# A change to a kernel

A Trainium2 kernel in raw Bass. Each change is traced through the code before it is run; then its result is given, and at the end why.

## The inputs

From the reference program:

~~~python
D_MODEL = 1024
BATCH = 1
SEQ = 256
DEPTH = 1
CHUNK = 64
EPS = 1e-6
GLA_HEADS = 4
GLA_DK = 128
GLA_DV = 128
GLA_LOWRANK = 16
GLA_TAU = 16.0
GLA_QK = GLA_HEADS * GLA_DK
GLA_V = GLA_HEADS * GLA_DV
SGU_GROUPS = 4
SGU_GROUP_DIM = 128
SGU_BLOCK = 128
SGU_W = SGU_GROUPS * SGU_GROUP_DIM
PEER_HEADS = 8
PEER_DKEY = 256
PEER_NKEYS = 128
PEER_TOPK = 16
PEER_EXPERTS = PEER_NKEYS * PEER_NKEYS
PEER_TOKEN_BLOCK = 128
IN_COLS = (GLA_QK, GLA_QK, GLA_V, GLA_V, GLA_LOWRANK, SGU_W, SGU_W, D_MODEL, D_MODEL)
IN_WIDTH = sum(IN_COLS)
GRID_W = 64
CTX_LEN = 256
RET_HEADS = 4
RET_DK = 256
RET_DV = 512
RET_CHUNK = 128
FOURIER_GROUPS = 4
FOURIER_DG = 256
D_FF = 2816
ROPE_BASE = 10000.0
N_MOD = 9
RET_QK = RET_HEADS * RET_DK
RET_V = RET_HEADS * RET_DV
FOURIER_W = FOURIER_GROUPS * FOURIER_DG
IN_COLS_2 = 2 * RET_QK + 2 * RET_V + FOURIER_W + 2 * D_MODEL
_drawn_inputs = setup_inputs
def setup_inputs(seed=0):
    out = dict(first_inputs(seed))
    for name, value in second_inputs(seed + 1).items():
        if name != "x":
            out[name + "_2"] = value
    return out
def setup_inputs(seed=0):
    import zlib
    import numpy as np
    out = dict(_drawn_inputs(seed))
    spreads = {}
    factors = {'gla_norm_g': 3.865,
     'sgu_ln_g': 6.014,
     'sgu_ln_b': 6.093,
     'sgu_b': 3.85,
     'final_g': 2.771,
     'c_ctx_2': 3.789,
     'b_ada_2': 3.154,
     'norm_ffn1_2': 8.0,
     'norm_mix_2': 8.0,
     'ret_gn_w_2': 25.823,
     'norm_ffn2_2': 31.095,
     'norm_final_2': 8.103}
    for name, (base, spread) in spreads.items():
        noise = np.random.default_rng([zlib.crc32(name.encode()), seed]).standard_normal(out[name].shape)
        drawn = base * np.exp(spread * noise) if base else spread * noise
        out[name] = __import__('jax').numpy.asarray(drawn.astype(out[name].dtype))
    for name, factor in factors.items():
        out[name] = (out[name] * factor).astype(out[name].dtype)
    return out
~~~

## The kernel

This version passes the check below. Parts that the changes do not touch are left out, as marked.

~~~python
import concourse.bass as bass
from concourse import mybir
from contextlib import ExitStack
F32 = mybir.dt.float32
F32R = mybir.dt.float32r
U32 = mybir.dt.uint32
ACT = mybir.ActivationFunctionType
ALU = mybir.AluOpType
AXX = mybir.AxisListType.X
P = 128
D = 1024
KB = D // P
T = 256
# ... lines 14 to 43 left out
C0, _n = {}, 0
for _name, _count in ORDER:
    C0[_name] = _n
    _n += _count
NCH = _n
COLS = {}
_n = 0
for _name, _count in [("norm1", 8), ("norm2", 8), ("final", 8), ("gla", 4), ("ffn1", 8), ("mix", 8),
                      ("ffn2", 8), ("last", 8), ("gn", 16), ("bada", MODB)]:
# ... lines 53 to 58 stand in the diff
    def __init__(self, eng, sem, spacer=None):
        self.eng, self.sem, self.spacer, self.n, self.it, self.per = eng, sem, spacer, 0, None, 0
    def link(self, ins):
        self.n += 1
        ins.then_inc(self.sem, 1)
        self.eng.wait_ge(self.sem, at(self.n, self.per, self.it))
# ... lines 65 to 67 left out
        self.it, self.per, self.start = it, per, self.n
# ... lines 69 to 71 left out
        self.it, self.per = None, 0
# ... lines 73 to 78 left out
def build(nc, a, out):
    ctx = ExitStack()
    with ctx:
# ... lines 82 to 84 left out
        def sb(name, shape, offset=None, dt=F32):
# ... lines 86 to 95 left out
        H = sb("H", [P, KB, T])
        XH = sb("XH", [P, KB, T], dt=F32R)
        XL = sb("XL", [P, KB, T], dt=F32R)
        AH = sb("AH", [P, 2, T], dt=F32R)
        AL = sb("AL", [P, 2, T], dt=F32R)
        REG = place[0]
        G = sb("G", [P, NKEYS, T])
        CL = sb("CL", [P, NCOLS])
# ... lines 104 to 106 left out
        ONES = sb("ONES", [P, P])
        ZR = sb("ZR", [P, P])
        EPSC = sb("EPSC", [P, 1])
# ... lines 110 to 117 left out
        WA2 = sb("WA2", [17, 512])
# ... lines 119 to 126 left out
        TMP8 = sb("TMP8", [P, KB, T])
        RMS = sb("RMS", [P, T])
        UM = sb("UM", [P, P])
# ... lines 130 to 146 left out
        SC = sb("SC", [P, 16, TT, NKEYS], REG)
# ... lines 148 to 171 left out
        HX = sb("HX", [P, KB, 2 * T], 57344)
# ... lines 173 to 179 left out
        TMP16 = sb("TMP16", [P, KB, 2 * T], R2)
        RMS5 = sb("RMS5", [P, 2 * T])
# ... lines 182 to 212 left out
        ps = ctx.enter_context(nc.psum_tensor("ps", [P, 8, 512], F32))
        def col(name, k):
            return CL[:, COLS[name] + k:COLS[name] + k + 1]
        XH2_8 = XH2[:, 0:KB * T].rearrange("p (k t) -> p k t", k=KB)
        XL2_8 = XL2[:, 0:KB * T].rearrange("p (k t) -> p k t", k=KB)
        XH2_16 = XH2[:, :].rearrange("p (k t) -> p k t", k=KB)
        XL2_16 = XL2[:, :].rearrange("p (k t) -> p k t", k=KB)
# ... lines 220 to 223 left out
        ring_evac = s["ring_evac"]
# ... lines 225 to 228 left out
        U_BRANCH = U_FEAT + 28
        U_WOUT = U_BRANCH + 8
        U_WQ = U_WOUT + 8
        U_GATES = U_WQ + 16
        U_PROJ = U_GATES + 16
        U_WOUT2 = U_PROJ + 8
        U_END = U_WOUT2 + 8
        block = ctx.enter_context(nc.Block())
        @block.sync
        def _(sp):
# ... lines 239 to 247 stand in the diff
                sp.dma_start(dst, a[name]).then_inc(s["const_landed"], 16)
            with sp.Fori(0, 18) as it:
                for j in range(4):
                    sp.wait_ge(lo_ready, at(j + 1, 4, it))
                    load(j, it * 4 + (j + 4))
            sp.wait_ge(lo_ready, 73)
            load(0, 76)
            with sp.Fori(0, MODB // 4) as it:
                for j in range(4):
                    sp.wait_ge(chunk_done, at(74 + j, 4, it))
                    load((77 + j) % 4, it * 4 + (77 + j))
            with sp.Fori(0, (NCH - 149) // 4) as it:
# ... lines 260 to 266 stand in the diff
        def _(pool):
# ... lines 268 to 274 stand in the diff
            pool.wait_ge(s["iota_ready"], 1)
            pool.wait_ge(chunk_done, ADA)
            pool.iota(IOTA[:, :], [[1, P]], 0, 0, allow_small_or_imprecise_dtypes=True).then_inc(s["iota_ready"], 1)
            pool.wait_ge(s["iota_ready"], 2)
            with pool.Fori(0, T // 16) as it:
                for q in range(2):
                    pool.wait_ge(s["oi_ready"], at(q + 1, 2, it))
                    pool.tensor_tensor(OI[:, q, :, :], OI[:, q, :, :],
                                       SLT[:, 2, bass.ds(it * 16 + 8 * q, 8)].unsqueeze(2).to_broadcast([P, 8, P]),
                                       ALU.mult).then_inc(s["gi_ready"], 1)
# ... lines 285 to 291 stand in the diff
            pool.dma_start(ROPE[:, :, :], a["rope"]).then_inc(s["tables_landed"], 16)
# ... lines 293 to 296 left out
        def _(act):
            step = Tally(act, s["act_step"])
            def split_hi(c, it=None, n=0):
                slot = c % 4
                act.wait_ge(landed[slot], at(16 * (c // 4 + 1), 4 * n, it))
# ... lines 302 to 327 stand in the diff
                split_hi(c + 2)
                if c in (4, 8, 12):
                    n = c // 4 - 1
                    act.wait_ge(chunk_done, c + 1)
                    act.activation((KT, VT, SV)[n][:, :, :], ps[:, 4 + 2 * (n % 2):6 + 2 * (n % 2), :],
                                   (ACT.Copy, ACT.Copy, ACT.Gelu_apprx_tanh)[n]).then_inc(s["tok_ready"], 1)
            with act.Fori(0, 7) as it:
                for j in range(4):
                    split_hi(C0["feat"] + j + 2, it, 4)
                    act.wait_ge(chunk_done, at(C0["feat"] + j + 1, 4, it))
                    act.activation(PROJ[:, bass.ds(it * 4 + j, 1), :], ps[:, (U_FEAT + j) % 4, 0:T].unsqueeze(1),
                                   ACT.Copy).then_inc(ring_evac, 1)
# ... lines 340 to 342 left out
            act.activation(LG1[:, :, :], LG1[:, :, :], ACT.Ln, bias=ONES[:, 0:1]).then_inc(s["ln_ready"], 1)
# ... lines 344 to 347 left out
            act.wait_ge(ring_evac, U_BRANCH)
# ... lines 349 to 352 left out
            act.activation(MV[:, :, 1:2], MV[:, :, 1:2], ACT.Sqrt, bias=EPSC[:, 0:1]).then_inc(s["sgu_std"], 1)
            act.wait_ge(s["o_ready"], 1)
            o_ps = ps[:, 4:6, :].rearrange("p b (h t) -> p (b h) t", t=T)
            act.activation(OG[:, :, :], o_ps, ACT.Copy, scale=float(P) ** -0.5).then_inc(s["og_ready"], 1)
            act.activation(SQ2[:, :, :], o_ps, ACT.Square, scale=float(P) ** -0.5).then_inc(s["og_sq"], 1)
            act.wait_ge(s["og_sum"], 1)
            act.activation(RMS2[:, :, :], ps[:, 6:8, :].rearrange("p b (h t) -> p (b h) t", t=T), ACT.Sqrt,
                           bias=EPSC[:, 0:1], scale=1.0 / P).then_inc(s["og_rms"], 1)
            act.wait_ge(s["ya_ready"], 1)
            act.activation(XH[:, 0:4, :], OG[:, :, :], ACT.Copy).then_inc(s["y_hi"], 1)
            act.wait_ge(s["yb_ready"], 1)
            act.activation(XH[:, 4:8, :], PROJ[:, 8:12, :], ACT.Copy).then_inc(s["y_hi"], 1)
# ... lines 365 to 368 left out
            act.activation(MH[:, :, :], MG[:, :, :], ACT.Copy).then_inc(s["m_hi"], 1)
# ... lines 370 to 377 stand in the diff
                act.activation(QT[:, j, :], ps[:, (U_WQ + j) % 4, 0:T], ACT.Copy).then_inc(ring_evac, 1)
            def scores(i, j, it):
                act.wait_ge(s["scores_ready"], at(j + 5, 4, it) if it is not None else i + 5)
                dst = SC[:, bass.ds(it * 4 + j, 1), :, :] if it is not None else SC[:, i:i + 1, :, :]
                act.activation(dst, ps[:, 4 + j, 0:2 * P].rearrange("p (o a k) -> p o a k", o=1, a=TT),
                               ACT.Copy).then_inc(s["sc_ready"], 1)
            act.sem_inc(s["sc_ready"], 4)
            with act.Fori(0, 3) as it:
                for j in range(4):
                    split_hi(C0["wq"] + j + 2, it, 4)
                    query(C0["wq"] + j, j, it)
# ... lines 389 to 391 left out
            for j in range(4):
# ... lines 393 to 397 left out
                act.activation(QT[:, j, :], ps[:, (U_WQ + j) % 4, 0:T], ACT.Copy).then_inc(ring_evac, 1)
# ... lines 399 to 404 left out
            act.activation(LGD[:, 2, :], LGD[:, 1, :], ACT.Ln, bias=ONES[:, 0:1]).then_inc(s["lgd_ready"], 1)
            act.sem_inc(s["mrow_ready"], 2)
            with act.Fori(0, MODB // 8) as it:
                for q in range(2):
                    act.wait_ge(chunk_done, at(ADA + 4 * q + 4, 8, it))
                    act.activation(MROW[0:2, bass.ds(it * 1024 + 512 * q, 512)], ps[0:2, 6 + q, :],
                                   ACT.Copy).then_inc(s["mrow_ready"], 1)
# ... lines 412 to 415 left out
            act.activation(SLT[:, 2, :], ps[:, 5, 0:T], ACT.Copy).then_inc(s["slots_ready"], 1)
            act.sem_inc(s["g_ready"], 2)
            with act.Fori(0, T // 16) as it:
                for q in range(2):
                    act.wait_ge(s["onehot_used"], at(q + 3, 2, it))
                    act.activation(G[:, :, bass.ds(it * 16 + 8 * q, 8)],
                                   ps[:, 2 * q:2 * q + 2, :].rearrange("p b (t i) -> p i (b t)", t=4),
                                   ACT.Copy).then_inc(s["g_ready"], 1)
            PC = C0["peer"]
            def expert_hi(e, it=None):
# ... lines 426 to 428 left out
                src = G[:, e, :] if it is None else G[:, bass.ds(it * 4 + e, 1), :]
                dst = AH[:, e % 2, :] if it is None else AH[:, e % 2, :].unsqueeze(1)
                act.activation(dst, src, ACT.Copy).then_inc(s["a_hi"], 1)
# ... lines 432 to 450 left out
            act.activation(ps[:, 127 % 4, 0:T], ps[:, 127 % 4, 0:T],
# ... lines 452 to 459 stand in the diff
                        c = up + 2 * f
# ... lines 461 to 463 left out
                        act.activation(TA[:, f, 0:width], ps[:, 2 * f, 0:width],
                                       ACT.Silu).then_inc(s["ffn_silu"], 1)
                        act.wait_ge(s["ffn_prod"], at(n * FF + f + 3, 2, it))
                        act.activation(HIDH[:, bass.ds(it * 2 + f, 1), 0:width], HT[:, f, 0:width].unsqueeze(1),
                                       ACT.Copy).then_inc(s["ffn_hi"], 1)
                with act.Fori(0, 5) as it:
                    for j in range(4):
                        split_hi(down + j + 2, it, 4)
# ... lines 472 to 483 stand in the diff
            act.sem_inc(s["sg_ready"], 1)
            with act.Fori(0, RH) as it:
# ... lines 486 to 488 left out
                for j in range(4):
                    split_hi(HC + j + 2, it, 12)
                act.wait_ge(chunk_done, at(HC + 4, 12, it))
                act.wait_ge(s["pv_ready"], it + 1)
                act.wait_ge(s["qk_ready"], at(1, 1, it))
                act.activation(KR[:, :, T:2 * T], ps[:, 2:4, T:2 * T], ACT.Copy).then_inc(s["kctx_ready"], 1)
                for j in range(4, 8):
                    split_hi(HC + j + 2, it, 12)
                act.wait_ge(chunk_done, at(HC + 8, 12, it))
                act.activation(VR[:, :, :], ps[:, 4:8, :], ACT.Copy).then_inc(s["v_ready"], 1)
                for j in range(8, 12):
                    split_hi(HC + j + 2, it, 12)
                act.wait_ge(chunk_done, at(HC + 12, 12, it))
# ... lines 502 to 505 left out
                act.activation(OMV[:, :, 1:2], OMV[:, :, 1:2], ACT.Sqrt, bias=EPSC[:, 0:1]).then_inc(s["o_std"], 1)
                act.wait_ge(s["yt_ready"], at(2, 1, it))
                act.activation(YRH[:, bass.ds(it * 4, 4), :], YT[:, :, :], ACT.Copy).then_inc(s["yr_hi"], 1)
            for c in range(8):
                split_hi(C0["four"] + c + 2)
                if c in (3, 7):
# ... lines 512 to 515 left out
                    act.activation(FT[:, :, n * 512:n * 512 + 512], ps[:, 4 + 2 * n:6 + 2 * n, :],
                                   ACT.Copy).then_inc(s["ft_ready"], 1)
            with act.Fori(0, 4) as it:
                for j in range(4):
                    split_hi(C0["gates"] + j + 2, it, 4)
                    act.wait_ge(chunk_done, at(C0["gates"] + j + 1, 4, it))
                    act.activation(GS[:, bass.ds(it * 4 + j, 1), :], ps[:, (U_GATES + j) % 4, 0:T].unsqueeze(1),
                                   ACT.Sigmoid).then_inc(ring_evac, 1)
            for n in range(KB):
                act.wait_ge(s["dft_tok"], n + 1)
                act.activation(AB[:, n, :], ps[:, 4 + n % 4, :], ACT.Copy).then_inc(s["ab_ready"], 1)
            act.wait_ge(s["dft_feat"], 1)
            act.activation(YFH[:, :, :], ps[:, 0:4, :].rearrange("p b (g t) -> p (b g) t", t=T),
                           ACT.Copy).then_inc(s["yf_hi"], 1)
# ... lines 530 to 532 left out
            act.wait_ge(s["mg2_ready"], 1)
            act.activation(XH2_8, MG2[:, :, :], ACT.Copy).then_inc(s["m2_hi"], 1)
# ... lines 535 to 546 stand in the diff
            def split_lo(c, it=None, n=0):
                slot = c % 4
# ... lines 549 to 579 stand in the diff
                split_lo(c + 2)
                if c == 0:
                    dve.wait_ge(s["pool_consts"], 5)
                    dve.wait_ge(chunk_done, 1)
                    dve.tensor_copy(ALR[0:16, :], ps[0:16, 3, 0:T]).then_inc(ring_evac, U_FEAT)
# ... lines 585 to 590 stand in the diff
            step.link(ins)
            for tt in range(TT):
# ... lines 593 to 595 left out
            dve.scalar_tensor_tensor(LOGA[:, :, :], ps[:, 4:6, :], 0.0, LG1[:, :, :], ALU.min,
                                     ALU.subtract).then_inc(s["loga_ready"], 1)
            dve.wait_ge(s["exs_ready"], 1)
            dve.tensor_tensor(KT[:, :, :], KT[:, :, :], EXS[:, :, :], ALU.mult).then_inc(s["kdec_ready"], 1)
            dve.wait_ge(s["sgu_std"], 1)
            step.link(dve.reciprocal(MV[:, :, 1:2], MV[:, :, 1:2]))
# ... lines 602 to 641 left out
            dve.tensor_tensor(XL[:, 4:8, :], PROJ[:, 8:12, :], XH[:, 4:8, :].bitcast(F32),
                              ALU.subtract).then_inc(s["y_lo"], 1)
            dve.wait_ge(s["sig_ready"], 1)
            with dve.Fori(0, 2) as it:
                step.begin(it, 4)
                for j in range(4):
# ... lines 648 to 650 left out
                    dve.tensor_tensor(TMPM[:, :, :].unsqueeze(2),
                                      ps[:, (U_BRANCH + j) % 4, :].rearrange("p (b o t) -> p b o t", b=2, o=1),
                                      gates, ALU.mult).then_inc(ring_evac, 1)
                    dve.wait_ge(ring_evac, at(U_BRANCH + j + 1, 4, it))
                    step.link(dve.tensor_tensor(MG[:, bass.ds(it * 4 + j, 1), :], TMPM[:, 0:1, :], TMPM[:, 1:2, :],
                                                ALU.add))
# ... lines 657 to 659 left out
            dve.tensor_tensor(ML[:, :, :], MG[:, :, :], MH[:, :, :].bitcast(F32), ALU.subtract).then_inc(s["m_lo"], 1)
            with dve.Fori(0, 2) as it:
                for j in range(4):
                    split_lo(C0["wout"] + j + 2, it, 4)
                    dve.wait_ge(chunk_done, at(C0["wout"] + j + 1, 4, it))
# ... lines 665 to 672 stand in the diff
                units = [(side, tt) for side in range(2) for tt in range(TT)]
                step.apart()
# ... lines 675 to 785 left out
            def expert(e, it=None):
# ... lines 787 to 789 left out
                dve.tensor_tensor(g, ps[:, q, 0:T].unsqueeze(1), g, ALU.mult).then_inc(s["gated_ready"], 1)
            def expert_lo(e, it=None):
                g = G[:, e:e + 1, :] if it is None else G[:, bass.ds(it * 4 + e, 1), :]
                dve.wait_ge(s["a_hi"], at(e + 1, 4, it))
                dve.tensor_tensor(AL[:, e % 2:e % 2 + 1, :], g, AH[:, e % 2:e % 2 + 1, :].bitcast(F32),
                                  ALU.subtract).then_inc(s["a_lo"], 1)
# ... lines 796 to 811 left out
            expert(127)
# ... lines 813 to 821 stand in the diff
                        c = up + 2 * f
                        split_lo(c + 2, it, 4)
# ... lines 824 to 826 left out
                        dve.tensor_tensor(HT[:, f, 0:width], TA[:, f, 0:width], ps[:, 2 * f + 1, 0:width],
                                          ALU.mult).then_inc(s["ffn_prod"], 1)
                        dve.wait_ge(s["ffn_hi"], at(n * FF + f + 1, 2, it))
                        dve.tensor_tensor(HIDL[:, bass.ds(it * 2 + f, 1), 0:width], HT[:, f, 0:width].unsqueeze(1),
                                          HIDH[:, bass.ds(it * 2 + f, 1), 0:width].bitcast(F32),
                                          ALU.subtract).then_inc(s["ffn_lo"], 1)
                with dve.Fori(0, 5) as it:
                    for j in range(4):
                        split_lo(down + j + 2, it, 4)
# ... lines 836 to 853 stand in the diff
            for name in ("p_ready", "on_ready", "yt_ready"):
                dve.sem_inc(s[name], 1)
            with dve.Fori(0, RH) as it:
                step.begin(it, 7)
                dve.wait_ge(s["decay_exp"], at(2, 2, it))
                dve.tensor_tensor(EF[:, 0:2, :], EF[:, 0:2, :], MASK[:, 0, :, :], ALU.mult)
                step.link(dve.tensor_tensor(EB[:, 0:2, :], EB[:, 0:2, :], MASK[:, 1, :, :], ALU.mult))
                step.link(dve.tensor_tensor(EF[:, :, :], EF[:, :, :], EB[:, :, :], ALU.add))
                for j in range(4):
                    split_lo(HC + j + 2, it, 12)
                dve.wait_ge(chunk_done, at(HC + 4, 12, it))
                cos, sin = ROPE[:, 0, :], ROPE[:, 1, :]
                for b, dst in ((0, QR), (2, KR)):
# ... lines 867 to 880 left out
                dve.scalar_tensor_tensor(PT[:, :, :], ps[:, 0:2, :].rearrange("p b (g t) -> p (b g) t", t=T),
                                         1.0 / 16.0, EF[:, :, :], ALU.mult, ALU.mult).then_inc(s["p_ready"], 1)
# ... lines 883 to 900 left out
                for v in range(4):
                    gain = CL[:, bass.ds(it * 4 + (COLS["gn"] + v), 1)]
# ... lines 903 to 906 left out
                dve.tensor_tensor(YRL[:, bass.ds(it * 4, 4), :], YT[:, :, :],
                                  YRH[:, bass.ds(it * 4, 4), :].bitcast(F32), ALU.subtract).then_inc(s["yr_ready"], 1)
# ... lines 909 to 915 left out
            dve.tensor_tensor(YFL[:, :, :], ps[:, 0:4, :].rearrange("p b (g t) -> p (b g) t", t=T),
                              YFH[:, :, :].bitcast(F32), ALU.subtract).then_inc(s["yf_ready"], 1)
            with dve.Fori(0, 2) as it:
                step.begin(it, 4)
                for j in range(4):
# ... lines 921 to 924 left out
                    dve.tensor_tensor(TMP2[:, :, :].unsqueeze(2),
                                      ps[:, (U_PROJ + j) % 4, :].rearrange("p (b o t) -> p b o t", b=2, o=1),
                                      gates, ALU.mult).then_inc(ring_evac, 1)
                    dve.wait_ge(ring_evac, at(U_PROJ + j + 1, 4, it))
                    step.link(dve.tensor_tensor(MG2[:, bass.ds(it * 4 + j, 1), :], TMP2[:, 0:1, :], TMP2[:, 1:2, :],
                                                ALU.add))
# ... lines 931 to 933 left out
            dve.tensor_tensor(XL2_8, MG2[:, :, :], XH2_8.bitcast(F32), ALU.subtract).then_inc(s["m2_lo"], 1)
            with dve.Fori(0, 2) as it:
                for j in range(4):
                    split_lo(C0["wout2"] + j + 2, it, 4)
                    dve.wait_ge(chunk_done, at(C0["wout2"] + j + 1, 4, it))
                    m = bass.ds(it * 4 + j, 1)
# ... lines 940 to 949 stand in the diff
                pe.wait_ge(lo_ready, at(split_index(c) + 1, n, it))
            def bank_free(u, it=None, n=4):
                if u >= 4:
                    pe.wait_ge(ring_evac, at(u - 3, n, it))
            def product(dst, wh, wl, xh, xl, start, stop, check=True):
# ... lines 955 to 964 stand in the diff
                ins.then_inc(chunk_done, 1)
            def token_chunk(c, part, bank, tiles, xh, xl, it=None, n=0):
                split_ready(c, it, n)
                slot = c % 4
                for kk in range(2):
                    k = 2 * part + kk
                    w = slice(kk * 512, kk * 512 + 512)
                    for tt in range(tiles):
                        t = slice(tt * P, tt * P + P)
                        dst = ps[:, bank + tt, :]
                        pe.matmul(dst, xh[:, k, t], WH[:, slot, w], start=(k == 0), stop=False)
                        pe.matmul(dst, xl[:, k, t], WH[:, slot, w], start=False, stop=False)
# ... lines 977 to 990 stand in the diff
                    pe.wait_ge(s["tok_ready"], 1)
                token_chunk(c, part, 4 + 2 * (n % 2), TT, XH, XL)
            pe.wait_ge(ring_evac, U_FEAT)
            with pe.Fori(0, 7) as it:
# ... lines 995 to 1001 stand in the diff
            ins.then_inc(s["z_ready"], 1)
            pe.wait_ge(s["loga_ready"], 1)
            for tt in range(TT):
                pe.matmul(ps[:, 6 + tt, :], UM[:, :], LOGA[:, tt, :], start=True, stop=True)
# ... lines 1006 to 1011 left out
            pe.wait_ge(ring_evac, U_BRANCH)
            for c in range(NCK):
                rows = slice((c % 2) * CHUNK, (c % 2) * CHUNK + CHUNK)
# ... lines 1015 to 1027 left out
            for g in range(4):
                for nb in range(TT):
                    t0 = (g % 2) * T + nb * P
                    dst = ps[:, g // 2, t0:t0 + P]
# ... lines 1032 to 1039 left out
            with pe.Fori(0, 2) as it:
                for j in range(4):
# ... lines 1042 to 1044 left out
                    for k in range(KB):
                        w = slice(k * P, k * P + P)
                        dst = ps[:, (U_BRANCH + j) % 4, (k // 4) * T:(k // 4) * T + T]
                        ins = product(dst, WH[:, c % 4, w], WL[:, c % 4, w], XH[:, k, :], XL[:, k, :],
# ... lines 1049 to 1051 left out
            with pe.Fori(0, 2) as it:
                for j in range(4):
# ... lines 1054 to 1060 stand in the diff
                for tt in range(TT):
                    ins = pe.matmul(ps[:, 4 + j, tt * P:tt * P + P], QT[:, j, tt * P:tt * P + P], K12T[:, j % 2, :],
                                    start=True, stop=True)
                ins.then_inc(s["scores_ready"], 1)
            pe.sem_inc(s["scores_ready"], 4)
# ... lines 1066 to 1072 stand in the diff
            pe.wait_ge(s["cs_ready"], 1)
# ... lines 1074 to 1117 left out
            for b in range(4):
                for i in range(4):
                    pe.matmul(ps[:, 4 + b, i * P:i * P + P], ZR[0:1, :], ONES[0:1, :], start=(i == 0), stop=False,
# ... lines 1121 to 1130 left out
            with pe.Fori(0, 31) as it:
                for e in range(2, 6):
# ... lines 1133 to 1145 stand in the diff
                    kk = slice(k, k + 1) if it is None else bass.ds(it * 4 + k, 1)
                    for m in range(KB):
                        w = slice(m * P, m * P + P)
                        if width > T:
                            dst, opens = ps[:, m, :].unsqueeze(1), True
                        else:
                            dst, opens = ps[:, 4 + m // 2, (m % 2) * T:(m % 2) * T + T].unsqueeze(1), m % 2 == 0
                        ins = product(dst, WH[:, c % 4, w], WL[:, c % 4, w], HIDH[:, kk, 0:width], HIDL[:, kk, 0:width],
                                      first and opens, last, check=False)
                    ins.then_inc(chunk_done, 1)
                hidden(downc, 0, first=True)
                with pe.Fori(0, 5) as it:
                    for j in range(4):
# ... lines 1159 to 1176 stand in the diff
                pe.wait_ge(s["yt_ready"], it + 1)
                for j in range(4):
                    token_chunk(HC + 4 + j, j, 4, 4, XH2_16, XL2_16, it, 12)
# ... lines 1180 to 1186 left out
                for j in range(4):
                    feature_chunk(HC + 8 + j, ps[:, 2 + j // 2, (j % 2) * T:(j % 2) * T + T],
# ... lines 1189 to 1221 left out
            pe.wait_ge(ring_evac, U_PROJ)
            for n in range(KB):
                dst = ps[:, n // 2, (n % 2) * T:(n % 2) * T + T]
# ... lines 1225 to 1232 left out
            with pe.Fori(0, 2) as it:
                for j in range(4):
                    c, b = C0["proj"] + 3 * j, (U_PROJ + j) % 4
                    bank_free(U_PROJ + j, it)
                    feature_chunk(c, ps[:, b, 0:T], YRH, YRL, it, 12, stop=False)
                    feature_chunk(c + 1, ps[:, b, 0:T], YRH, YRL, it, 12, k0=KB, start=False)
                    feature_chunk(c + 2, ps[:, b, T:2 * T], YFH, YFL, it, 12)
            pe.wait_ge(s["m2_lo"], 1)
            with pe.Fori(0, 2) as it:
                for j in range(4):
# ... lines 1243 to 1249 stand in the diff
    import numpy as np
    def features(w):
        k, n = w.shape
# ... lines 1253 to 1343 left out
~~~

## The check

Each version is built for the chip and then run in the instruction-level simulator with its race detector on. The run must end, and the outputs must be finite and agree with the reference within bounds. A version can fail by a data race, a semaphore race, a deadlock, NaN or inf, wrong values, a read of memory that it has not written, or a refusal by the build. The simulator fills memory that was never written with NaN and refuses most reads of bytes that still belong to an earlier tile. The race detector takes semaphore waits and drains, with what follows from them, as order. Queue order serves between TensorE's matmuls and transposes, except in the row-tile case below; on another engine it does not order a compute instruction's write after an earlier compute instruction's read, whatever the distance. It also counts as data races, when nothing orders them, two engines on one PSUM bank and 32-partition quadrant, reads included; two matmuls from different row tiles of one tiling mode into one bank and quadrant; and two Pool instructions in which different Q7 cores both read or both write the same 16 partitions, the cores being counted from each operand's start partition. A wait on an engine's compute instruction covers its earlier compute instructions. Most reads of SBUF or PSUM bytes last written under another tensor's name are refused, padding included.

## Change 1, to the kernel above

~~~diff
--- before.py
+++ after.py
@@ -53,6 +53,7 @@
     COLS[_name] = _n
     _n += _count
 NCOLS = _n
+SPLIT_NORM = {0: 0, 1: 1, 3: 2, 4: 3, 5: 4}
 def at(first, step, it):
     return first if it is None else it * step + first
 class Tally:
@@ -239,9 +240,10 @@
             def load(slot, c, count=0):
                 sp.dma_start(RAW[:, slot, :], a["wstream"][c]).then_inc(landed[slot], 16)
             sp.dma_start(H[:, :, :], a["xT"]).then_inc(s["x_landed"], 16)
+            sp.dma_start(CL[:, :], a["cols"]).then_inc(s["cols_landed"], 16)
             for c in range(4):
                 load(c, c)
-            for dst, name in ((CL[:, :], "cols"), (WA2[:, :], "wa2b"), (UM[:, :], "umat"),
+            for dst, name in ((WA2[:, :], "wa2b"), (UM[:, :], "umat"),
                               (BONES[:, :], "bones"), (WST[:, :, :], "wsT"), (BS[:, :], "bs"),
                               (LNG[:, :], "lng"), (LNB[:, :], "lnb"), (IDENT[:, :], "ident"),
                               (K12T[:, :, :], "k12T"), (CS[:, :, :], "cT"), (LGD[:, 0, :], "decays")):
@@ -260,7 +262,7 @@
                 for j in range(4):
                     sp.wait_ge(lo_ready, at(149 + j - 3 - MODB, 4, it))
                     load((149 + j) % 4, it * 4 + (149 + j))
-            sp.wait_ge(s["norm_out"], 7)
+            sp.wait_ge(s["norm_out"], 7 * KB)
             sp.dma_start(out, HX[:, :, 0:T]).then_inc(s["out_written"], 16)
             sp.wait_ge(s["out_written"], 16)
         @block.gpsimd
@@ -268,7 +270,7 @@
             for n, (dst, value) in enumerate(((ONES, 1.0), (ZR, 0.0), (EPSC, EPS), (ALR, 1.0))):
                 pool.memset(dst[:, :], value).then_inc(s["pool_consts"], 1)
                 pool.wait_ge(s["pool_consts"], n + 1)
-            pool.wait_ge(s["const_landed"], 16 * 12)
+            pool.wait_ge(s["const_landed"], 16 * 11)
             pool.memset(WST[64:128, :, 0:64], 0.0).then_inc(s["pool_consts"], 1)
             pool.wait_ge(ring_evac, U_WOUT)
             pool.iota(IOTA16[:, :], [[1, TOPK]], 0, 0, allow_small_or_imprecise_dtypes=True).then_inc(s["iota_ready"], 1)
@@ -285,7 +287,7 @@
             pool.wait_ge(chunk_done, C0["up1"])
             pool.dma_start(HX[:, :, T:2 * T], a["ctxT"]).then_inc(s["ctx_landed"], 16)
             pool.dma_start(IDENT2[:, :], a["ident"]).then_inc(s["tables_landed"], 16)
-            pool.wait_ge(s["norm_out"], 3)
+            pool.wait_ge(s["norm_out"], 3 * KB)
             pool.dma_start(DIST[:, :, :, :], a["dist"]).then_inc(s["tables_landed"], 16)
             pool.wait_ge(chunk_done, C0["heads"])
             pool.dma_start(MASK[:, :, :, :], a["mask"]).then_inc(s["tables_landed"], 16)
@@ -302,26 +304,28 @@
                 if c >= 4:
                     act.wait_ge(chunk_done, at(c - 3, n, it))
                 act.activation(WH[:, slot, :], RAW[:, slot, :], ACT.Copy).then_inc(hi_ready, 1)
-            def norm(n, src, tmp, rms, xh, shift=None, last=False):
-                act.activation(tmp, src, ACT.Square).then_inc(s["norm_sq"], 1)
+            def norm(n, src, tmp, width, rms, xh, ready, shift=None):
+                for k in range(KB):
+                    act.wait_ge(ready[0], ready[1](k))
+                    act.activation(tmp[:, k, 0:width], src[:, k, 0:width], ACT.Square).then_inc(s["norm_sq"], 1)
                 act.wait_ge(s["norm_sum"], n + 1)
-                act.activation(rms, ps[:, 4, 0:rms.shape[1]], ACT.Sqrt, bias=EPSC[:, 0:1],
+                act.activation(rms[:, 0:width], ps[:, 4, 0:width], ACT.Sqrt, bias=EPSC[:, 0:1],
                                scale=1.0 / D).then_inc(s["norm_rms"], 1)
-                if last:
+                if xh is None:
                     return
-                act.wait_ge(s["norm_out"], n + 1)
-                if shift is None:
-                    act.activation(xh, tmp, ACT.Copy).then_inc(s["norm_hi"], 1)
-                    return
-                for half in range(rms.shape[1] // T):
-                    for k in range(KB):
-                        cols = slice(half * T, half * T + T)
-                        ins = act.activation(xh[:, k, cols], tmp[:, k, cols], ACT.Identity,
-                                             bias=shift(k, half))
-                ins.then_inc(s["norm_hi"], 1)
+                for k in range(KB):
+                    act.wait_ge(s["norm_out"], n * KB + k + 1)
+                    if shift is None:
+                        ins = act.activation(xh[:, k, :], tmp[:, k, 0:width], ACT.Copy)
+                    else:
+                        for half in range(width // T):
+                            cols = slice(half * T, half * T + T)
+                            ins = act.activation(xh[:, k, cols], tmp[:, k, cols], ACT.Identity,
+                                                 bias=shift(k, half))
+                    ins.then_inc(s["norm_hi"], 1)
             act.wait_ge(s["x_landed"], 16)
-            act.wait_ge(s["pool_consts"], 5)
-            norm(0, H[:, :, :], TMP8[:, :, :], RMS[:, :], XH[:, :, :])
+            act.wait_ge(s["pool_consts"], 4)
+            norm(0, H, TMP8, T, RMS, XH, (s["x_landed"], lambda k: 16))
             split_hi(0)
             split_hi(1)
             for c in range(0, 13):
@@ -370,8 +374,7 @@
             with act.Fori(0, 2) as it:
                 for j in range(4):
                     split_hi(C0["wout"] + j + 2, it, 4)
-            act.wait_ge(ring_evac, U_WQ)
-            norm(1, H[:, :, :], TMP8[:, :, :], RMS[:, :], XH[:, :, :])
+            norm(1, H, TMP8, T, RMS, XH, (ring_evac, lambda k: U_WOUT + k + 1))
             def query(c, j, it):
                 act.wait_ge(chunk_done, at(c + 1, 4, it))
                 act.wait_ge(s["scores_ready"], at(j + 1, 4, it))
@@ -452,8 +455,7 @@
                            ACT.Gelu_apprx_tanh).then_inc(s["gelu_ready"], 1)
             expert_hi(127)
             split_hi(PC + 257)
-            act.wait_ge(s["peer_added"], 1)
-            norm(2, H[:, :, :], TMP16[:, :, 0:T], RMS5[:, 0:T], None, last=True)
+            norm(2, H, TMP16, T, RMS5, None, (s["peer_added"], lambda k: k // 2 + 1))
             def ffn(n, up, down, width):
                 with act.Fori(0, FF // 2) as it:
                     for f in range(2):
@@ -472,12 +474,10 @@
                 for c in range(down + 22, min(down + 24, NCH)):
                     split_hi(c)
             act.wait_ge(s["ctx_landed"], 16)
-            act.wait_ge(s["norm_out"], 3)
-            norm(3, HX[:, :, :], TMP16[:, :, :], RMS5[:, :], XH2_16,
+            norm(3, HX, TMP16, 2 * T, RMS5, XH2_16, (s["norm_out"], lambda k: 2 * KB + k + 1),
                  lambda k, half: MOD[:, k, half:half + 1])
             ffn(0, C0["up1"], C0["down1"], 2 * T)
-            act.wait_ge(s["hx_ready"], 1)
-            norm(4, HX[:, :, :], TMP16[:, :, :], RMS5[:, :], XH2_16,
+            norm(4, HX, TMP16, 2 * T, RMS5, XH2_16, (s["hx_ready"], lambda k: k + 1),
                  lambda k, half: MOD[:, 24 + k, half:half + 1])
             HC = C0["heads"]
             act.wait_ge(s["tables_landed"], 64)
@@ -535,12 +535,10 @@
             with act.Fori(0, 2) as it:
                 for j in range(4):
                     split_hi(C0["wout2"] + j + 2, it, 4)
-            act.wait_ge(ring_evac, U_END)
-            norm(5, HX[:, :, 0:T], TMP16[:, :, 0:T], RMS5[:, 0:T], XH2_8,
+            norm(5, HX, TMP16, T, RMS5, XH2_8, (ring_evac, lambda k: U_WOUT2 + k + 1),
                  lambda k, half: MOD[:, 48 + k, half:half + 1])
             ffn(1, C0["up2"], C0["down2"], T)
-            act.wait_ge(s["hx_ready"], 2)
-            norm(6, HX[:, :, 0:T], TMP16[:, :, 0:T], RMS5[:, 0:T], None, last=True)
+            norm(6, HX, TMP16, T, RMS5, None, (s["hx_ready"], lambda k: KB + k + 1))
         @block.vector
         def _(dve):
             step = Tally(dve, s["dve_step"], s["dve_spacer"])
@@ -549,31 +547,30 @@
                 dve.wait_ge(hi_ready, at(split_index(c) + 1, n, it))
                 dve.tensor_tensor(WL[:, slot, :], RAW[:, slot, :], WH[:, slot, :].bitcast(F32),
                                   ALU.subtract).then_inc(lo_ready, 1)
-            def norm(n, src, tmp, rms, xh, xl, gain, shift=None, dst=None):
+            def norm(n, src, tmp, width, rms, xh, xl, gain, shift=None, dst=None):
                 dve.wait_ge(s["norm_rms"], n + 1)
-                step.link(dve.reciprocal(rms, rms))
-                o = tmp if dst is None else dst
-                for half in range(rms.shape[1] // T):
-                    for k in range(KB):
-                        cols = slice(half * T, half * T + T)
-                        ins = dve.scalar_tensor_tensor(o[:, k, cols], src[:, k, cols], gain(k, half),
-                                                       rms[:, cols], ALU.mult, ALU.mult)
-                ins.then_inc(s["norm_out"], 1)
-                if dst is not None:
-                    return
-                dve.wait_ge(s["norm_hi"], n + 1 - (n > 2))
-                if shift is None:
-                    dve.tensor_tensor(xl, tmp, xh.bitcast(F32), ALU.subtract).then_inc(s["norm_lo"], 1)
-                    return
-                for half in range(rms.shape[1] // T):
-                    for k in range(KB):
-                        cols = slice(half * T, half * T + T)
-                        ins = dve.scalar_tensor_tensor(xl[:, k, cols], tmp[:, k, cols], shift(k, half),
-                                                       xh[:, k, cols].bitcast(F32), ALU.add, ALU.subtract)
-                ins.then_inc(s["norm_lo"], 1)
-            dve.wait_ge(s["const_landed"], 16 * 12)
-            norm(0, H[:, :, :], TMP8[:, :, :], RMS[:, :], XH[:, :, :], XL[:, :, :],
-                 lambda k, half: col("norm1", k))
+                step.link(dve.reciprocal(rms[:, 0:width], rms[:, 0:width]))
+                halves = [(h, slice(h * T, h * T + T)) for h in range(width // T)]
+                def rest(k):
+                    dve.wait_ge(s["norm_hi"], SPLIT_NORM[n] * KB + k + 1)
+                    if shift is None:
+                        ins = dve.tensor_tensor(xl[:, k, :], tmp[:, k, 0:width], xh[:, k, :].bitcast(F32), ALU.subtract)
+                    else:
+                        for half, cols in halves:
+                            ins = dve.scalar_tensor_tensor(xl[:, k, cols], tmp[:, k, cols], shift(k, half),
+                                                           xh[:, k, cols].bitcast(F32), ALU.add, ALU.subtract)
+                    ins.then_inc(s["norm_lo"], 1)
+                for k in range(KB):
+                    for half, cols in halves:
+                        ins = dve.scalar_tensor_tensor((tmp if dst is None else dst)[:, k, cols], src[:, k, cols],
+                                                       gain(k, half), rms[:, cols], ALU.mult, ALU.mult)
+                    ins.then_inc(s["norm_out"], 1)
+                    if dst is None and k:
+                        rest(k - 1)
+                if dst is None:
+                    rest(KB - 1)
+            dve.wait_ge(s["cols_landed"], 16)
+            norm(0, H, TMP8, T, RMS, XH, XL, lambda k, half: col("norm1", k))
             split_lo(0)
             split_lo(1)
             for c in range(0, 13):
@@ -585,6 +582,7 @@
             with dve.Fori(0, 7) as it:
                 for j in range(4):
                     split_lo(C0["feat"] + j + 2, it, 4)
+            dve.wait_ge(s["const_landed"], 16 * 11)
             dve.wait_ge(s["tok_ready"], 3)
             for tt in range(TT):
                 ins = dve.bn_stats(ST6[:, tt, :], SV[:, tt, :])
@@ -665,8 +663,7 @@
                     m = bass.ds(it * 4 + j, 1)
                     dve.tensor_tensor(H[:, m, :], ps[:, (U_WOUT + j) % 4, 0:T].unsqueeze(1), H[:, m, :],
                                       ALU.add).then_inc(ring_evac, 1)
-            norm(1, H[:, :, :], TMP8[:, :, :], RMS[:, :], XH[:, :, :], XL[:, :, :],
-                 lambda k, half: col("norm2", k))
+            norm(1, H, TMP8, T, RMS, XH, XL, lambda k, half: col("norm2", k))
             def top_head(hd):
                 dve.wait_ge(s["sc_ready"], hd * 2 + 6)
                 step.link(dve.tensor_copy(STG[:, :, :, :], SC[:, bass.ds(hd * 2, 2), :, :]))
@@ -813,9 +810,11 @@
             expert_lo(127)
             split_lo(PC + 257)
             dve.wait_ge(chunk_done, C0["up1"])
-            dve.tensor_tensor(H[:, :, :], H[:, :, :], ps[:, 4:8, :].rearrange("p b (g t) -> p (b g) t", t=T),
-                              ALU.add).then_inc(s["peer_added"], 1)
-            norm(2, H[:, :, :], None, RMS5[:, 0:T], None, None, lambda k, half: col("final", k), dst=HX)
+            for b in range(4):
+                hb = H[:, 2 * b:2 * b + 2, :]
+                dve.tensor_tensor(hb, hb, ps[:, 4 + b, :].rearrange("p (g t) -> p g t", t=T),
+                                  ALU.add).then_inc(s["peer_added"], 1)
+            norm(2, H, None, T, RMS5, None, None, lambda k, half: col("final", k), dst=HX)
             def ffn(n, up, down, width, halves):
                 with dve.Fori(0, FF // 2) as it:
                     for f in range(2):
@@ -836,18 +835,18 @@
                 for c in range(down + 22, min(down + 24, NCH)):
                     split_lo(c)
                 dve.wait_ge(chunk_done, down + FF)
-                for half in range(halves):
-                    for m in range(KB):
+                for m in range(KB):
+                    for half in range(halves):
                         src = ps[:, m, half * T:half * T + T] if width > T else ps[:, 4 + m // 2, (m % 2) * T:(m % 2) * T + T]
                         dst = HX[:, m, half * T:half * T + T]
                         ins = dve.scalar_tensor_tensor(dst, src, GH[:, n, m, half:half + 1], dst, ALU.mult, ALU.add)
-                ins.then_inc(s["hx_ready"], 1)
+                    ins.then_inc(s["hx_ready"], 1)
             dve.wait_ge(s["ctx_landed"], 16)
             dve.sem_inc(s["ffn_prod"], 2)
-            norm(3, HX, TMP16, RMS5[:, :], XH2_16, XL2_16,
+            norm(3, HX, TMP16, 2 * T, RMS5, XH2_16, XL2_16,
                  lambda k, half: SCG[:, 0, k, half:half + 1], lambda k, half: MOD[:, k, half:half + 1])
             ffn(0, C0["up1"], C0["down1"], 2 * T, 2)
-            norm(4, HX, TMP16, RMS5[:, :], XH2_16, XL2_16,
+            norm(4, HX, TMP16, 2 * T, RMS5, XH2_16, XL2_16,
                  lambda k, half: SCG[:, 1, k, half:half + 1], lambda k, half: MOD[:, 24 + k, half:half + 1])
             HC = C0["heads"]
             dve.wait_ge(s["tables_landed"], 64)
@@ -940,10 +939,10 @@
                     dve.scalar_tensor_tensor(HX[:, m, 0:T], ps[:, (U_WOUT2 + j) % 4, 0:T].unsqueeze(1),
                                              MOD[:, bass.ds(it * 4 + (40 + j), 1), 0], HX[:, m, 0:T],
                                              ALU.mult, ALU.add).then_inc(ring_evac, 1)
-            norm(5, HX, TMP16, RMS5[:, 0:T], XH2_8, XL2_8,
+            norm(5, HX, TMP16, T, RMS5, XH2_8, XL2_8,
                  lambda k, half: SCG[:, 2, k, half:half + 1], lambda k, half: MOD[:, 48 + k, half:half + 1])
             ffn(1, C0["up2"], C0["down2"], T, 1)
-            norm(6, HX, None, RMS5[:, 0:T], None, None, lambda k, half: col("last", k), dst=HX)
+            norm(6, HX, None, T, RMS5, None, None, lambda k, half: col("last", k), dst=HX)
         @block.tensor
         def _(pe):
             def split_ready(c, it=None, n=0):
@@ -955,10 +954,12 @@
                 pe.matmul(dst, wh, xh, start=start, stop=False, skip_group_check=not check)
                 pe.matmul(dst, wh, xl, start=False, stop=False, skip_group_check=not check)
                 return pe.matmul(dst, wl, xh, start=False, stop=stop, skip_group_check=not check)
-            def feature_chunk(c, dst, xh, xl, it=None, n=0, k0=0, start=True, stop=True, inc=True):
+            def feature_chunk(c, dst, xh, xl, it=None, n=0, k0=0, start=True, stop=True, norm=None):
                 split_ready(c, it, n)
                 slot = c % 4
                 for k in range(KB):
+                    if norm is not None:
+                        pe.wait_ge(s["norm_lo"], SPLIT_NORM[norm] * KB + k + 1)
                     w = slice(k * P, k * P + P)
                     ins = product(dst, WH[:, slot, w], WL[:, slot, w], xh[:, k0 + k, :], xl[:, k0 + k, :],
                                   start and k == 0, stop and k == KB - 1)
@@ -977,14 +978,13 @@
                         ins = pe.matmul(dst, xh[:, k, t], WL[:, slot, w], start=False, stop=(k == KB - 1))
                 ins.then_inc(chunk_done, 1)
             def norm_sum(n, tmp, width):
-                pe.wait_ge(s["norm_sq"], n + 1)
                 for k in range(KB):
+                    pe.wait_ge(s["norm_sq"], n * KB + k + 1)
                     ins = pe.matmul(ps[:, 4, 0:width], ONES[:, :], tmp[:, k, 0:width], start=(k == 0), stop=(k == KB - 1))
                 ins.then_inc(s["norm_sum"], 1)
-            pe.wait_ge(s["pool_consts"], 5)
+            pe.wait_ge(s["pool_consts"], 4)
             norm_sum(0, TMP8, T)
-            pe.wait_ge(s["norm_lo"], 1)
-            feature_chunk(0, ps[:, 3, 0:T], XH, XL)
+            feature_chunk(0, ps[:, 3, 0:T], XH, XL, norm=0)
             for c in range(1, 13):
                 n, part = divmod(c - 1, 4)
                 if n == 2 and part == 0:
@@ -995,7 +995,8 @@
                 for j in range(4):
                     bank_free(U_FEAT + j, it)
                     feature_chunk(C0["feat"] + j, ps[:, (U_FEAT + j) % 4, 0:T], XH, XL, it, 4)
-            pe.wait_ge(s["const_landed"], 16 * 12)
+            pe.wait_ge(s["pool_consts"], 5)
+            pe.wait_ge(s["const_landed"], 16 * 11)
             pe.wait_ge(s["tok_ready"], 3)
             for tt in range(TT):
                 ins = pe.matmul(ps[:, 4 + tt, :], ALR[0:17, tt * P:tt * P + P], WA2[:, :], start=True, stop=True)
@@ -1054,7 +1055,6 @@
                     bank_free(U_WOUT + j, it)
                     feature_chunk(C0["wout"] + j, ps[:, (U_WOUT + j) % 4, 0:T], MH, ML, it, 4)
             norm_sum(1, TMP8, T)
-            pe.wait_ge(s["norm_lo"], 2)
             def scores(j, it):
                 pe.wait_ge(ring_evac, at(U_WQ + j + 1, 4, it))
                 pe.wait_ge(s["sc_ready"], at(j + 1, 4, it))
@@ -1066,7 +1066,7 @@
             with pe.Fori(0, 4) as it:
                 for j in range(4):
                     bank_free(U_WQ + j, it)
-                    feature_chunk(C0["wq"] + j, ps[:, (U_WQ + j) % 4, 0:T], XH, XL, it, 4)
+                    feature_chunk(C0["wq"] + j, ps[:, (U_WQ + j) % 4, 0:T], XH, XL, it, 4, norm=None if j else 1)
                     if j:
                         scores(j - 1, it)
                 scores(3, it)
@@ -1133,13 +1133,12 @@
                     pair(e, it)
             down(126, PC + 254)
             down(127, PC + 255, last=True)
-            pe.wait_ge(s["peer_added"], 1)
             norm_sum(2, TMP16, T)
             def ffn(n, upc, downc, width, xh, xl):
                 with pe.Fori(0, FF // 2) as it:
                     for j in range(4):
                         pe.wait_ge(s["ffn_prod"], at(n * FF + j // 2 + 1, 2, it))
-                        feature_chunk(upc + j, ps[:, j, 0:width], xh, xl, it, 4)
+                        feature_chunk(upc + j, ps[:, j, 0:width], xh, xl, it, 4, norm=None if j else (3, 5)[n])
                 pe.wait_ge(s["ffn_lo"], FF * (n + 1))
                 def hidden(c, k, it=None, step_=4, first=False, last=False):
                     split_ready(c, it, step_)
@@ -1159,18 +1158,16 @@
                         hidden(downc + 1 + j, 1 + j, it)
                 hidden(downc + 21, 21, last=True)
             norm_sum(3, TMP16, 2 * T)
-            pe.wait_ge(s["norm_lo"], 3)
             ffn(0, C0["up1"], C0["down1"], 2 * T, XH2_16, XL2_16)
-            pe.wait_ge(s["hx_ready"], 1)
             norm_sum(4, TMP16, 2 * T)
-            pe.wait_ge(s["norm_lo"], 4)
             HC = C0["heads"]
             pe.sem_inc(s["pv_ready"], 1)
             with pe.Fori(0, RH) as it:
                 pe.wait_ge(s["p_ready"], it + 1)
                 pe.wait_ge(s["sg_ready"], it + 1)
                 for j in range(2):
-                    feature_chunk(HC + j, ps[:, j, 0:T], XH2_16[:, :, 0:T], XL2_16[:, :, 0:T], it, 12)
+                    feature_chunk(HC + j, ps[:, j, 0:T], XH2_16[:, :, 0:T], XL2_16[:, :, 0:T], it, 12,
+                                  norm=None if j else 4)
                 for j in range(2, 4):
                     feature_chunk(HC + j, ps[:, j, :], XH2_16, XL2_16, it, 12)
                 pe.wait_ge(s["on_ready"], it + 1)
@@ -1243,7 +1240,6 @@
                     bank_free(U_WOUT2 + j, it)
                     feature_chunk(C0["wout2"] + j, ps[:, (U_WOUT2 + j) % 4, 0:T], XH2_8, XL2_8, it, 4)
             norm_sum(5, TMP16, T)
-            pe.wait_ge(s["norm_lo"], 5)
             ffn(1, C0["up2"], C0["down2"], T, XH2_8, XL2_8)
             norm_sum(6, TMP16, T)
 def lay_out(x):
~~~

### Trace

1. Hunks in order.
 - `SPLIT_NORM = {0: 0, 1: 1, 3: 2, 4: 3, 5: 4}` maps a norm number to its rank among split norms.
 - SP: `CL` moves to its own semaphore `cols_landed`; the const list falls to 11 entries; the output waits for `7 * KB`.
 - Pool: const wait 16*11; `norm_out` wait `3 * KB`.
 - ACT `norm`: squares per k with a per-k wait, Sqrt, then copies per k with `norm_hi` per k. Call sites pass `ready`.
 - DVE `norm`: per-k `norm_out`, `rest(k)` with per-k `norm_lo`; PEER add split into four; ffn add looped m-major; const wait moved later.
 - PE: `norm_sum` waits per k; `feature_chunk` gains `norm=`; removed waits on `norm_lo`, `peer_added`, `hx_ready`, `pool_consts` 5.

2. Names. `s["cols_landed"]` must exist. The creation of `s` lies in left-out lines 82 to 84, which the diff does not alter. Other semaphores such as `const_landed` come from the same unseen place; whether `s` creates names on demand is not visible. The changed listing has no hunk there, so this stays an unseen line. `feature_chunk` loses `inc=True`; the printed calls with keywords use `it, 12, stop=False`, `k0=KB, start=False`, and `n` positional, and none prints `inc=`.

3. Const count. The old list had `cols` plus 11 names: wa2b, umat, bones, wsT, bs, lng, lnb, ident, k12T, cT, decays. Now 11, and `16 * 11` matches in Pool, DVE and PE. Each waits for the full total, so no partial count is used.

4. Who uses constants between the early start and the later const wait? On ACT, norm 0 needs `EPSC` (third memset) and `ONES` is PE's; both close on `pool_consts` 4, since Pool waits n+1 after each memset. Pool constant 5 is the `WST` memset, after const 11. ACT previously waited 5, which covered the const landing. Does ACT later read constants? `act.activation(LG1..., bias=ONES[:, 0:1])` is ordered by value 4. `EPSC` likewise. Reads of other const tensors by ACT in the left-out lines come after `z_ready`, which PE signals after its const wait. The `LGD[:, 0, :]` read is in lines 399 to 404, after long chains. `CS` use stands after `ln_ready` at the unseen 344 to 347 or later; ACT waits there on PE or DVE results that follow const 11.

5. DVE: `dve.wait_ge(s["cols_landed"], 16)` precedes `col("norm1", k)`. It then copies `ALR[0:16, :]` after `pool_consts` 5, an unchanged line, so ALR's memset is ordered. `LNG`, `LNB` reads follow the moved `const_landed` wait. The wait precedes `bn_stats` and closes it. PE's `WA2` read follows `const_landed` and `pool_consts` 5. `WST` matmuls come later on PE, so value 5 orders the memset.
 CL on DVE in later norms is covered. CL bada readers in left-out code on DVE follow this too.

6. ACT/DVE/PE interplay for norm 0. Square k increments `norm_sq` to k+1; PE waits `0*8+k+1`. PE's last matmul increments `norm_sum` to 1. ACT then Sqrt, reading bank 4. DVE waits `norm_rms` 1, reciprocal linked, writes `tmp[:, k]`. Is TMP8[:,k] write ordered after PE read? Via `norm_sum`, yes; and after ACT's Square via PE's wait or `norm_rms`. DVE increments `norm_out`, k=0 no rest; k=1 then `rest(0)` waits `norm_hi` 1. ACT waits `norm_out` n*8+1, copies chunk 0, increments. No cycle: `rest(k-1)` needs ACT chunk k-1, which needs `norm_out` k, already given.
 Same-engine read after write in `rest`: `tmp[:, k]` written by DVE, read by DVE. The wait on `norm_hi` k+1 follows from ACT's wait on `norm_out` k+1, incremented by DVE's own write, so ordered.

7. Counts of `norm_out`: norms 0 to 6 each give 8, so norm 2 ends at 24 = `3 * KB` and norm 6 at 56 = `7 * KB`. `norm_hi`: norm 0 ends 8, 1 ends 16, norm 3 uses 2*8, 4 uses 24, 5 uses 32. ACT returns early for norms 2 and 6 (`xh is None`). `norm_lo` matches. `norm_sq` counts n*8 and every norm squares eight times. The final 56 fits an ordinary count.
 Is the increment on an instruction inside the half loop enough? `ins` is the last half; a wait on an engine's compute instruction covers its earlier compute instructions.

8. Norm 1: ACT waits `ring_evac` at `U_WOUT + k + 1`, with m = it*4+j, so evacuation k gives H[:, k]. The DVE write increments exactly per k and `U_WQ = U_WOUT + 8`. Do other engines increment `ring_evac`? ACT does so in features and queries, and DVE in branch and wout. During wout only DVE increments, and ACT's queries come after norm 1. So each value is reached by one increment. The in-place add reads H and the wait covers it.
 Could Square write TMP8 while something still reads it? Norm 0's TMP8 readers: PE's sum, ACT copy and DVE rest, all far earlier; DVE's `norm_lo` 8 was awaited by PE. Does TMP8 share bytes with another tensor? `sb("TMP8", [P, KB, T])` has no offset, so it follows the tensors before it, on bytes of `G` and others that are used only later. Bank 4 for the sum: PE writes `ps[:, 4, ...]` in norm 1 after wout. The last earlier bank 4 readers were `o_ps` ACT reads, ordered by `og_sq`. PE order against them is unaltered.
 But the Square starting early overlaps DVE's ongoing adds: ACT reads H[:,k], DVE writes other k. Disjoint. H is not rewritten until PEER, and DVE waits for `norm_rms` 2 before that, which covers ACT's Squares.

9. Norm 1's XH writes. Previously ACT waited `ring_evac, U_WQ` before; XH was read by branch matmuls on PE (`XH[:, k, :]`) and `XL` too. DVE writes XL after `norm_rms`, after `norm_sum`, after PE's in-order matmuls of wout. ACT's XH write follows `norm_sum`. Closed by `act.wait_ge(s["norm_sum"], n + 1)`.

10. PE wq: `feature_chunk(... norm=None if j else 1)` in a Fori of 4. At j=0 per trip waits `norm_lo` 8+k+1; on later trips the value is already 16 and passes. A wait with ge on a monotone semaphore whose next increments belong to norm 3: norm 3's DVE work follows PE chunk `up1`, so not racing. j=1 reads all k after j=0's waits. For trip 0, j=0 all eight waits precede.
 Deadlock: PE at j=0 first runs `split_ready(c)`, needing `lo_ready` for wq chunk 0. DVE issues `split_lo(wq+0)` before norm 1: wout loops split c+2, so the last two wout trips split wq 0 and 1. Good. ACT similarly. For norm 0: `feature_chunk(0)` calls split_ready(0) first, then waits; `split_lo(0)` on DVE comes after norm 0, whose norm needs PE only for norm_sum. Closed. RAW slot 0 loads come from SP, independent.

11. Norm 2. DVE: four adds, each on bank 4+b, each incrementing `peer_added`; ACT waits k//2+1, values 1,1,2,2,…,4. PE's `norm_sum(2)` writes bank 4 once `norm_sq` reaches 17. That is met when ACT squared k=0, after `peer_added` 1, after DVE read bank 4. DVE add b=1 reads bank 5, a different bank. Closed for bank 4: add 0 covers it. Formerly PE waited for all; now only bank 4 matters.
 TMP16[:, :, 0:T] is written by Square: `TMP16` lies at `R2`, aliasing other region tensors. The readers of those bytes are PEER-phase items. ACT's previous wait `peer_added` 1 followed DVE's `chunk_done, C0["up1"]`, and add 0 follows that same wait. So the order is the same for PE and for DVE instructions preceding add 0. DVE adds 1 to 3 touch H and PSUM only. Width 256 of a 512-wide row, `tmp[:, k, 0:width]`, legal.

12. Norm 2 output: DVE writes `HX[:, k, 0:T]` with `dst=HX` at offset 57344; HX overlaps the bytes of `XH` and `XL`. The same ordering as before since `norm_rms` follows. Pool's context DMA into HX T:2T waits `chunk_done, C0["up1"]`, unchanged.
 For norm 2 `tmp` is None and `xh` None: `(tmp if dst is None else dst)` chooses dst; `rest` not called.

13. Norm 3. ACT squares `HX[:, k, 0:512]` into `TMP16` after `norm_out` 16+k+1. The TMP16 chunk k from norm 2 was read by PE; ACT passed `norm_sum` 3 in norm 2, so ordered. DVE does not write TMP16 in norm 2. PE `norm_sum(3)` writes bank 4 while ACT read bank 4 in Sqrt 2: PE waits `norm_sq` 25, an ACT instruction after Sqrt; a wait covers earlier ones. Bank-4 reading by DVE is done too. RMS5: ACT Sqrt 3 writes RMS5 while DVE norm 2 still reads RMS5? ACT's Sqrt follows `norm_sum` 4, after eight `norm_sq`, the last of which waited `norm_out` 24, the last read by DVE of norm 2. Closed.
 XH2_16 writes: ACT follows `norm_sum`. `MOD` shift and `SCG`: ready earlier through DVE; ACT's wait on `norm_out` orders DVE-made MOD.
 The Pool DMA of `DIST` after `norm_out` 24: the bytes of DIST are at an unseen offset. Formerly after norm 2's last write; now identical.

14. ffn 0 then norm 4. PE at up j=0 waits `(3, 5)[n]`: SPLIT_NORM 2 gives 16+k+1. PE writes banks 0 to 3; bank 4 not touched until down. PE's previous hold before ffn banks: `ffn_prod` sem_inc 2 precedes DVE norm 3, so PE can pass `ffn_prod` 1 early, after DVE finishes its four adds. Width 512, down phase uses all eight banks: `ffn_lo` 22 wait before `hidden`. ACT's Sqrt read of bank 4 is long earlier. Banks 0 to 3 at up: earlier PEER readers at `ps[:, 127 % 4]` are ordered by PE's down 127 chain. Fine.
 DVE residual: m-major, increments `hx_ready` per m: 8 for ffn 0, 8 for ffn 1. ACT norm 4 waits k+1; norm 6 waits 8+k+1. Dst `HX[:, m, half]` both halves done before the increment. Now PE `norm_sum(4)` writes bank 4 with the removed `hx_ready` wait, when width is 512: DVE reads `ps[:, m, ...]`, so bank 4 is read at m=4. PE's first matmul waits only `norm_sq` 33, that is ACT's Square for k=0, which needs only `hx_ready` 1, m=0 done. Does anything else keep PE off bank 4 until m=4? In `norm_sum` the loop waits `norm_sq` 4*8+1 and at once issues `pe.matmul(ps[:, 4, 0:width], ONES..., start=True)`. The removed line `pe.wait_ge(s["hx_ready"], 1)` was the earlier fence and its old value meant all m. Nothing printed replaces it.

15. Following it: with k=0, PE overwrites ps[:, 4, 0:512] while DVE is on m=1 or 2. DVE's m=4 residual then reads norm squares instead of the down product. PE write and DVE read of bank 4 are unordered: a data race on every schedule for the detector, values wrong too. The PSUM page of the Trainium skill says two engines on one bank and quadrant collide and need a semaphore guard by bank.

16. Others. Norm 6 after ffn 1 (width 256): bank `4 + m // 2`; m=0 and m=1 both read bank 4. `norm_sq` 49 needs `hx_ready` 9, only m=0. PE writes bank 4 while DVE reads m=1: the same fault again. Norm 5: PE bank 4 against `wout2` banks 0 to 3, fine. The heads read of `XH2_16` with `norm=4` at j=0 waits 24+k+1; j=1 onward covered.

17. Weighing: early phases close by per-k counters. The fault met first is PE's write of bank 4 in `norm_sum(4)` against DVE's m=4 residual read after ffn 0, with no path between them. The forecast is a data race on PSUM bank 4; wrong values would follow were it not reported.

Verdict before the run: it fails with a data race (chance of passing: 4 in 100).

### Result

The version failed with a data race.

~~~text
PsumBankConflict: PSUM bank conflict (core 0): PE WRITE(ps) and the earlier DVE READ(ps) both use PSUM bank 4, partitions 0-31, and nothing orders them: the earlier instruction is DVE instruction #1229 and engine PE is only synchronized with DVE instructions through #1222.
Prior Instruction I-2750 : DVE TensorScalarPtr out=[dt.float32@HX_121_set+2048:[[4096, 128], [1, 256]]] in=[dt.float32@ps_set+2048:[[4096, 128], [1, 256]], dt.float32@GH_61_set+8:[[32, 128], [1, 1]], dt.float32@HX_121_set+2048:[[4096, 128], [1, 256]]] op0=AluOpType.mult reverse0=False op1=AluOpType.add reverse1=False apply_transpose=False is_tensor_scalar_addr=False is_scalar_tensor_tensor=True is_tensor_tensor_scan=False negate_second_output=False 
Current Instruction I-5257 :  PE Matmult wait:S[norm_sq]>=33 out=[dt.float32@ps_set+2048:[[4096, 128], [1, 512]]] in=[dt.float32@TMP16_128_set:[[4096, 128], [1, 512]], dt.float32@ONES_62_set:[[128, 128], [1, 128]]] start_tensor_calc=True stop_tensor_calc=False tile_size=(128, 128) tile_position=(0, 0) 
~~~

## Trying a fix

Step 14 found it. DVE #1229 is the m=4, half 0 residual reading bank 4; #1222 is m=0, half 1, all that `norm_sq` 33 orders before PE's matmul. Restore PE's fence with the bank's last count: `hx_ready` 5, and 10 for step 16's twin in `norm_sum(6)`.

~~~diff
--- before.py
+++ after.py
@@ -1160,4 +1160,5 @@
             norm_sum(3, TMP16, 2 * T)
             ffn(0, C0["up1"], C0["down1"], 2 * T, XH2_16, XL2_16)
+            pe.wait_ge(s["hx_ready"], 5)
             norm_sum(4, TMP16, 2 * T)
             HC = C0["heads"]
@@ -1242,4 +1243,5 @@
             norm_sum(5, TMP16, T)
             ffn(1, C0["up2"], C0["down2"], T, XH2_8, XL2_8)
+            pe.wait_ge(s["hx_ready"], KB + 2)
             norm_sum(6, TMP16, T)
 def lay_out(x):
~~~

At width 512 bank 4 is read only at m=4, whose second half brings `hx_ready` to 5. At width 256 it is read at m=0 and m=1, so `KB + 2` covers both. DVE alone raises `hx_ready` and does not need the sum to get there, so neither a deadlock nor a semaphore race is added. The remaining risk is a later fault, in norm 5 or the heads, hidden by the first and resting on left-out lines. Chance of passing: 87 in 100.

The patched version passed the check.

The pass confirms both fences in the simulator; the patched version was not run on a chip. No run tested the `KB + 2` line alone, so it rests on the code. The patch cures the race with no surplus order: each wait ends at bank 4's last residual read. It gives up the overlap of PE's first sums with residuals up to that point, while ACT's squares stay early. Raising ACT's first wait in norms 4 and 6 would also serve, but would delay the squares.

## Why change 1 failed

The deciding rule is in the message and on the PSUM page of the Trainium skill: two engines on one bank and quadrant need ordering. Before the change, each ffn made one `hx_ready` increment, after its last residual. ACT's squares waited for it and PE's sum waited for the squares, which ordered bank 4 in norms 4 and 6 alike; PE's own wait before `norm_sum(4)` came on top of that. On a chip the page gives a hardware error if the two accesses coincide, and PE may overwrite the down product before DVE reads it.

The trace in hindsight. The forecast was right, and step 14 decided it. Step 15's "DVE's m=4 residual then reads norm squares" is too strong: the lack of order is certain, but the overwrite depends on timing. Step 16's second fault, norm 6 on bank 4 with `norm_sq` 6*8+1 = 49, follows from the code too; the message reports only the first, and the patched version fences both. Step 14 calls the removed PE wait the earlier fence, but it was not the only one: ACT's wait on the same count ordered bank 4 too, and `norm_sum(6)` had no PE wait on `hx_ready` to restore. Step 10 is wrong that norm 3's DVE work follows chunk `up1`: `chunk_done` at `C0["up1"]` counts the chunks before it, and `up1` itself waits for norm 3. Its conclusion stands. The pass settles the doubt about `cols_landed` in step 2; steps 4 and 11 rested partly on left-out lines.

To carry over. When one completion signal is split into per-chunk increments, check every resource the old signal also guarded: here the first chunk's release let PE overwrite a PSUM bank that a later chunk's read still needed.
